# A change to a kernel

A Trainium2 kernel in Tile. Each change is traced through the code before it is run; then its result is given, and at the end why.

## The inputs

From the reference program:

~~~python
D_MODEL = 1024
BATCH = 1
SEQ = 512
DEPTH = 2
GRID_W = 64
CTX_LEN = 256
EPS = 1e-6
D_LRU = D_MODEL // 4
LRU_HEADS = 4
LRU_HEAD_DIM = D_LRU // LRU_HEADS
CONV_W = 4
LRU_C = 8.0
MLA_V = 64
MLA_NOPE = 64
MLA_ROPE = 32
MLA_QK = MLA_NOPE + MLA_ROPE
D_MLA = D_MODEL // 2
MLA_HEADS = D_MLA // MLA_V
Q_RANK = 3 * D_MODEL // 8
KV_RANK = D_MODEL // 4
ROPE_FREQS = MLA_ROPE // 4
ROPE_BASE = 10000.0
D_POOL = D_MODEL // 4
POOL_WINDOWS = (2, 4, 8, 16)
POOL_GROUPS = len(POOL_WINDOWS)
POOL_GROUP_DIM = D_POOL // POOL_GROUPS
D_MIX = D_LRU + D_MLA + D_POOL
IN_SPLITS = (D_LRU, 2 * D_LRU, 2 * D_LRU + Q_RANK, 2 * D_LRU + Q_RANK + KV_RANK,
             2 * D_LRU + Q_RANK + KV_RANK + MLA_ROPE)
D_IN = IN_SPLITS[-1] + D_POOL
D_FF = 4 * D_MODEL
Q_BLOCK = 128
kernel_name = "hybrid_rglru_mla_pool_diffusion_block"
F32 = jnp.float32
~~~

The reference program's inputs, by name, type and shape:

~~~text
x: float32 [1, 512, 1024]
c: float32 [1, 1024]
ctx: float32 [1, 256, 1024]
c_ctx: float32 [1024]
w_mod: float32 [2, 1024, 6144]
b_mod: float32 [2, 6144]
g_norm1: float32 [2, 1024]
g_norm2: float32 [2, 1024]
w_in: float32 [2, 1024, 1440]
conv_w: float32 [2, 4, 256]
conv_b: float32 [2, 256]
lru_w_a: float32 [2, 2, 4, 64, 64]
lru_b_a: float32 [2, 2, 256]
lru_w_x: float32 [2, 2, 4, 64, 64]
lru_b_x: float32 [2, 2, 256]
lru_lambda: float32 [2, 2, 256]
g_q_lat: float32 [2, 384]
w_uq: float32 [2, 384, 768]
g_kv_lat: float32 [2, 256]
w_ukv: float32 [2, 256, 1024]
g_qn: float32 [2, 96]
g_kn: float32 [2, 96]
w_pool: float32 [2, 4, 64, 64]
pool_scale: float32 [2, 256]
w_out: float32 [2, 1024, 1024]
w_ff1: float32 [2, 1024, 4096]
w_ff2: float32 [2, 4096, 1024]
~~~

## The kernel

This version passes the check below. Parts that the changes do not touch are left out, as marked.

~~~python
from contextlib import ExitStack
import numpy as np
import concourse.bass as bass
import concourse.tile as tile
from concourse import mybir
from concourse._compat import with_exitstack
F32 = mybir.dt.float32
F32R = mybir.dt.float32r
I32 = mybir.dt.int32
BF16 = mybir.dt.bfloat16
AF = mybir.ActivationFunctionType
ALU = mybir.AluOpType
AX = mybir.AxisListType
D = 1024
L = 512
C = 256
T = L + C
GAP = 2
TG = T + GAP
CTX = L + GAP
DEPTH = 2
# ... lines 22 to 27 left out
HEADS = 8
# ... lines 29 to 31 left out
D_FF = 4096
KD = D // 128
W = 776
NSK = 5
FLOW = (
# ... lines 37 to 43 stand in the diff
NGROUP = NCH // GF
# ... lines 45 to 50 stand in the diff
    "tb0 zkr f1 q0 de1 ka0 de0 q1 qz0 ro0 KP0 f1 qz1 q2 sc0 KS0 sc1 KB0 lg0 qz2 QP0 VA0 QP1 lg1 gz0 qe0 lo0 gz1 "
    "QS0 KD0 lo1 VA1 S0 KP1 QS1 S1 S2 KS1 S3 S4 X0 KB1 X1 F0 S5 S6 f1 S7 QP3 QP2 S8 KD1 QS3 X2 S9 QS2 KP2 S10 F1 "
    "S11 f1 F2 S12 X3 KS2 S13 X4 F3 S14 X5 S15 X6 F4 S16 F5 X7 QP5 S17 f1 KB2 F6 S18 S19 S20 QP4 S21 F7 X8 S22 "
    "QS4 VA2 F8 KD2 S23 KP3 VA3 S24 QS5 X9 f1 KS3 S25 X10 S26 S27 F9 X11 F10 F11 S28 E0 X12 S29 S30 QP7 S31 X13 "
    "E1 KB3 F12 f1 S32 S33 QP6 E2 S34 S35 X14 F13 QS6 X15 KD3 S36 E3 S37 E4 F14 f1 F15 S38 QS7 f1 X16 S39 E5 X17 "
# ... lines 56 to 71 left out
EARLY, LATE = (0, 1, 6, 7), (2, 3, 4, 5)
# ... lines 73 to 77 left out
def block_names():
    names = []
    for l in range(DEPTH):
# ... lines 81 to 86 left out
        names += [(l, "out", h, j) for h in range(2) for j in range(KD // 2)]
        names += [(l, "ff1", c) for c in range(NCH)]
        names += [(l, "ff2", g, m) for g in range(NGROUP) for m in range(KD)]
    return names
BLOCKS = block_names()
BLOCK_AT = {n: i for i, n in enumerate(BLOCKS)}
PRM = {}
_n = 0
for _name, _w in (("g1", 8), ("g2", 8), ("cw", 8), ("cb", 2), ("ba", 4), ("bx", 4), ("lam", 4), ("gq", 3), ("gkv", 2),
# ... lines 96 to 99 left out
CST_IDENT, CST_R, CST_SELK, CST_SELQ, CST_KR = 0, 128, 256, 258, 259
NCST = 260
class Weights:
    def __init__(self, K, order, loads, splits):
        self.K, self.order, self.loads, self.splits = K, order, loads, splits
# ... lines 105 to 111 stand in the diff
            raw = K.rawp.tile([128, 1024], F32, tag="raw", name="raw")
# ... lines 113 to 119 stand in the diff
                continue
            raw = self.raw.pop(name)
            hi = K.wp.tile([128, 1024], F32R, tag="w", name="whi")
            if name[2:] == ("kr",):
                nc.scalar.copy(hi, raw)
                r3, h3 = (t.rearrange("p (k m) -> p k m", k=KD)[:, :, 0:64] for t in (raw, hi))
                nc.vector.tensor_tensor(h3, r3, h3.bitcast(F32), ALU.subtract)
                self.parts[name] = (hi,)
                self.split += 1
                continue
            lo = K.wp.tile([128, 1024], F32R, tag="w", name="wlo")
            nc.scalar.copy(hi, raw)
            nc.vector.tensor_tensor(lo, raw, hi.bitcast(F32), ALU.subtract)
            self.parts[name] = (hi, lo)
            self.split += 1
    def get(self, name):
        if self.order is None:
# ... lines 137 to 143 stand in the diff
    def get_raw(self, name):
        if self.order is None:
            self.asked.append(name)
# ... lines 147 to 155 stand in the diff
    def __call__(self, *a, **k):
        return self
    def __getitem__(self, i):
        return self
# ... lines 160 to 164 left out
class Kernel:
    def __init__(self, tc, args, pools, order):
        self.tc, self.nc = tc, tc.nc
        (self.x0, self.wb, self.pw, self.prm_d, self.cst_d, self.tbl, self.cvec, self.out, self.xd, self.yd, self.kd, self.xp, self.cd, self.xf, self.hd) = args
        (self.cp, self.sp, self.rawp, self.wp, self.tp, self.rowp, self.pp) = pools
        self.w = Weights(self, order, 3, 2)
        self.fill = []
        self.layer = 0
        self.stage_name, self.before, self.within = None, [], []
    def slot(self, name, dt=F32):
        tag = "f" if name in FLOW[self.layer].split() else "s"
        return self.sp.tile([128, W], dt, tag=tag, name=name, bufs=NFLOW if tag == "f" else NSLOT)
    def tiny(self, n, name="ty", tag="ty"):
        return self.tp.tile([128, n], F32, tag=tag, name=name, bufs=16)
    def psA(self, name="pa"):
        return self.pp.tile([128, 1024], F32, tag="A", name=name, bufs=2)
    def psB(self, name="pb"):
        return self.pp.tile([128, 512], F32, tag="B", name=name, bufs=4)
    def par(self, l, name, i=0):
        at, w = PRM[name]
# ... lines 185 to 191 left out
    def move(self, what, out, in_):
        if PLACE[what][self.layer] == "s":
            return self.nc.scalar.copy(out, in_)
# ... lines 195 to 199 left out
        if e == "g":
            return self.nc.gpsimd.tensor_scalar(out, in_, scale, 0.0, ALU.mult, ALU.add)
        return self.nc.vector.tensor_scalar(out, in_, scale, None, ALU.mult)
    def plus(self, what, out, in_, bias):
# ... lines 204 to 217 stand in the diff
        self.tt(name + ".l", lo[:, 0:n], src[:, 0:n], hi[:, 0:n].bitcast(F32), ALU.subtract)
        return hi, lo
    def rsqrt(self, v, n, r=None, sign=1.0):
        nc = self.nc
        ln, y, a, b = (self.tiny(n, f"rs{i}") for i in range(4))
        r = self.tiny(n, "rs4") if r is None else r
# ... lines 224 to 229 left out
    def rsqrt_dve(self, v, n, r=None, sign=1.0):
        nc = self.nc
        i, g = (self.tp.tile([128, n], I32, tag="ty", name=f"ri{j}", bufs=16) for j in range(2))
# ... lines 233 to 235 left out
        for j in range(3):
            a, b = (self.tiny(n, f"rn{k}") for k in range(2))
            o = self.tiny(n, "rn2") if r is None or j < 2 else r
            f = sign if j == 2 else 1.0
            nc.vector.tensor_tensor(a, y, y, ALU.mult)
            nc.vector.scalar_tensor_tensor(b, a, -0.5 * f, v, ALU.mult, ALU.mult)
# ... lines 242 to 247 stand in the diff
            self.tc.keep_in_program_order(ins)
    def stage(self, name, tables=None):
        if self.w.order is None:
            return
        if name == self.stage_name:
            return
        self.stage_name = name
        self.before, self.within = self.within[-8:], []
        if tables:
            self.queue(self.nc.scalar.preload_act_table_set(tables))
            self.before, self.within = self.within, []
    def queue(self, ins):
        for p in self.before:
            self.tc.add_manual_dep(ins.ins, p.name, mybir.DependencyInfo(
                mybir.DependencyClass.NoSync, mybir.DependencyReason.DATA), reason="table set")
        self.within.append(ins.ins)
    def fn(self, out, in_, func, **kw):
        ins = self.nc.scalar.activation(out, in_, func, **kw)
        if self.w.order is not None:
            self.queue(ins)
    def run_fill(self, n=1):
        for _ in range(n):
            if self.fill:
                self.fill.pop(0)()
    def consts(self):
# ... lines 273 to 279 stand in the diff
        nc.gpsimd.dma_start(out=self.prm, in_=self.prm_d)
        self.ident = self.cst[:, 0:128]
        self.ones = cp.tile([128, 1], F32, name="ones")
        nc.vector.memset(self.ones, 1.0)
        cs = cp.tile([128, 16], F32, name="cs")
        self.fn(cs, self.cv, AF.Silu)
        self.stage("start", "natural_log_exp_and_others")
# ... lines 287 to 291 left out
        nc.vector.tensor_tensor(self.ct[:, :, 2:4], c3, self.ct[:, :, 0:2].bitcast(F32), ALU.subtract)
    def decay(self, l):
        nc = self.nc
        at = l * NPRM + PRM["lam"][0]
# ... lines 296 to 314 left out
    def mod_block(self, l, g, n, kk):
        nc = self.nc
        hi, lo = self.w.get((l, "mod", g, n, kk))
        if kk == 0:
            self.modps = self.psB("modps")
        ps = self.modps
        for j in range(2):
            for i, w in enumerate((hi, lo)):
# ... lines 323 to 339 left out
    def mod_rows(self, todo):
        nc = self.nc
        raw, acc = {}, {}
        items = [(l, g, h * 8 + i) for l, g, h in todo for i in range(8)]
        def load(at):
            l, g, i = items[at]
            raw[at] = self.rawp.tile([128, 1024], F32, tag="raw", name="modraw")
            self.load(raw[at], self.wb[BLOCK_AT[l, "modt", g * 16 + i]])
        def item(at):
            if self.cb is None:
                self.cb = [self.wp.tile([128, 1024], F32, tag="w", name=f"cb{v}") for v in range(2)]
                for v, c in enumerate(self.cb):
# ... lines 352 to 359 left out
            r = raw.pop(at)
            junk = self.sp.tile([128, 1024], BF16, tag="f", name="junk", bufs=NFLOW)
            nv = streams(l, g)
            for v, c in enumerate(self.cb[:nv]):
                nc.vector.scalar_tensor_tensor(junk, r, 1.0, c, ALU.mult, ALU.mult,
                                               accum_out=acc[l, g][:, v * 16 + i:v * 16 + i + 1])
            if i % 8 == 7:
                h = slice(i - 7, i + 1)
# ... lines 368 to 379 left out
        at = l * NPRM + PRM[f"g{which}"][0]
# ... lines 381 to 386 left out
    def square(self, k, x, n, pool=False):
        nc = self.nc
        def sq_of(o):
            if pool:
                nc.gpsimd.tensor_tensor(o[:, 0:n], x[:, 0:n], x[:, 0:n], ALU.mult)
            else:
                nc.scalar.activation(o[:, 0:n], x[:, 0:n], AF.Square)
# ... lines 394 to 396 left out
        else:
            sq = self.slot("sq")
            sq_of(sq)
            add = nc.vector if k == KD - 1 else self.at("sq.a")
            add.tensor_tensor(self.acc[:, 0:n], self.acc[:, 0:n], sq[:, 0:n], ALU.add)
    def scaled(self, k, x, s, sh, ctx):
        nc = self.nc
        hi, lo = self.slot("xh", F32R), self.slot("xl", F32R)
        if sh is not None:
            nc.gpsimd.tensor_copy(hi[:, L:CTX], sh[:, :, k])
            nc.gpsimd.tensor_tensor(lo[:, L:CTX], sh[:, :, k], hi[:, L:CTX].bitcast(F32), ALU.subtract)
        for v, a, b, e in ((0, 0, 0, L),) + (((1, L, CTX, C),) if ctx else ()):
            sc = s[:, v, k:k + 1]
            nc.scalar.activation(hi[:, b:b + e], x[:, a:a + e], AF.Copy, scale=sc)
            nc.vector.scalar_tensor_tensor(lo[:, b:b + e], x[:, a:a + e], sc, hi[:, b:b + e].bitcast(F32),
                                           ALU.mult, ALU.subtract)
        return hi, lo
    def token_sums(self, sq, cols, ps, at, step, nt, first, last):
        nc = self.nc
        n = cols.shape[1] if self.w.order is not None else 1
        for tt in range(nt):
            o = at + tt * step
            nc.tensor.matmul(ps[:, o:o + n], lhsT=sq[:, tt * 128:(tt + 1) * 128], rhs=cols, start=first, stop=last)
    def norm_sums(self, ctx):
        nc = self.nc
        nt = 6 if ctx else 4
        ps = self.psB("nsum")
        self.token_sums(self.acc, self.ones, ps, 0, 1, nt, True, True)
        v = self.tiny(nt)
        nc.vector.tensor_scalar(v, ps[:, 0:nt], 1.0 / D, EPS, ALU.mult, ALU.add)
        return self.rsqrt(v, nt)
    def spread(self, r, nt):
        nc = self.nc
        out = []
        for a, b in ((0, 4), (4, nt)):
# ... lines 432 to 437 left out
            out.append(ps)
        return out
    def norm_spread(self, r, ctx):
        nc = self.nc
        ps = self.spread(r, 6 if ctx else 4)
        rb = self.slot("rb")
        nc.gpsimd.memset(rb[:, L:CTX], 1.0)
        nc.scalar.copy(rb[:, 0:L], ps[0])
        if ctx:
            nc.scalar.copy(rb[:, CTX:TG], ps[1][:, 0:C])
        return rb
    def gemm_mod(self, ps, w, xs, ctx, hook=None, ks=KORD, shift=True):
        if ctx and not shift:
            segs = [(ps[:, 0:512], slice(0, 512)), (ps[:, CTX:TG], slice(CTX, TG))]
        elif ctx:
            segs = [(ps[:, 0:512], slice(0, 512)), (ps[:, 512:TG], slice(512, TG))]
        else:
            segs = [(ps[:, 256:512], slice(0, 256)), (ps[:, 512:CTX + 256], slice(256, CTX))]
        for at, k in enumerate(ks):
            if at == 4 and hook:
                hook()
            wk = [t[:, k * 128:(k + 1) * 128] for t in w]
            if len(wk) == 1:
                for i in range(2):
                    for p, c in segs:
                        self.nc.tensor.matmul(p, lhsT=wk[0], rhs=xs[k][i][:, c], start=k == 0 and i == 0,
                                         stop=k == KD - 1 and i == 1)
                continue
            self.mm3(wk, xs[k], [(p, slice(0, 128), c) for p, c in segs], k == 0, k == KD - 1)
    def scaled_out(self, ps, ctx, name="t"):
# ... lines 468 to 471 left out
        nc.vector.tensor_tensor(t[:, 0:n], ps[:, o:o + n], self.rb[:, 0:n], ALU.mult)
        return t
    def biased(self, t, dst, ctx, func=AF.Identity):
        nc = self.nc
        nc.scalar.activation(dst[0], t[:, 0:L], func, bias=t[:, L:L + 1])
        if ctx:
            nc.scalar.activation(dst[1], t[:, CTX:TG], func, bias=t[:, L + 1:L + 2])
    def in_tile(self, l, m, ctx, hook=None):
        w = self.w.get((l, "in", m))
        ps = self.psA("inps")
# ... lines 482 to 490 left out
    def lru_conv(self, l, i, t):
# ... lines 492 to 497 left out
        for a, b, e in ((0, 0, L), (CTX, L, C)):
            o = xc[:, b:b + e]
            if PLACE["conv"][l] == "s":
                nc.scalar.activation(o, xp[:, a:a + e], AF.Identity, scale=self.par(l, "cw", i), bias=self.par(l, "cb", i))
            else:
                nc.vector.tensor_scalar(o, xp[:, a:a + e], self.par(l, "cw", i), self.par(l, "cb", i), ALU.mult, ALU.add)
# ... lines 504 to 507 left out
    def lru_gates(self, l, i, xc, xcs, w):
        nc = self.nc
        st = []
        for d in range(2):
            gates = []
            for gate, bias in enumerate(("ba", "bx")):
                ps = self.psA("gps")
                at = ((d * 2 + gate) * 2 + i) * 128
                self.mm3([t[:, at:at + 128] for t in w], xcs,
                         [(ps[:, 0:512], slice(0, 128), slice(0, 512)), (ps[:, 512:T], slice(0, 128), slice(512, T))],
                         True, True)
                g = self.slot("gate")
                self.fn(g[:, 0:T], ps[:, 0:T], AF.Sigmoid, bias=self.par(l, bias, d * 2 + i))
                gates.append(g)
# ... lines 522 to 526 left out
            st.append([d, r, ig, th])
        return st
    def lru_decay(self, l, i, st):
        nc = self.nc
        for s in st:
# ... lines 532 to 535 left out
            nc.scalar.activation(a2[:, 0:T], r[:, 0:T], AF.Square)
            nc.vector.scalar_tensor_tensor(th[:, 0:T], a2[:, 0:T], 1.0, th[:, 0:T], ALU.add, ALU.mult)
    def lru_scan(self, st):
# ... lines 539 to 542 left out
        for d, a, ig, th in st:
# ... lines 544 to 553 left out
            hs.append(h)
# ... lines 555 to 562 left out
    def pool_mix(self, l, i, ps, ctx):
# ... lines 564 to 566 left out
        for v in range(2 if ctx else 1):
# ... lines 568 to 573 left out
            nc.scalar.activation(u[:, 8:8 + e], t[:, b:b + e], AF.Identity, bias=t[:, L + v:L + v + 1])
            inv = self.slot("inv")
            self.load(inv[:, 0:e], self.tbl[1 + i, :, (L if v else 0):(T if v else L)])
            def step(src, lo, hi, s, p0):
                o = self.slot("ps2")
                self.tt("pool", o[p0:128, lo:hi], src[p0:128, lo - s:hi - s], src[p0:128, lo + s:hi + s], ALU.add)
                return o
# ... lines 581 to 594 left out
    def pool_out(self, l, i, mixed, ctx):
        nc = self.nc
        ps = self.psA("plps")
        if i == 0:
            raw = self.rawp.tile([128, 1024], F32, tag="raw", name="pwraw")
# ... lines 600 to 618 left out
        ps = self.psB("lsum")
# ... lines 620 to 666 left out
    def key_rope(self, z, tk):
        nc = self.nc
        low = self.slot("krl")
# ... lines 670 to 674 left out
        ps = self.psB("krs")
# ... lines 676 to 685 left out
    def values(self, l, pp, half, kvn, w, vt):
        nc = self.nc
        ps = self.psA("vps")
# ... lines 689 to 694 left out
        for q in range(2):
            t = self.slot("vt", F32R)
            t4 = t[:, 0:T].rearrange("p (t f d) -> p t f d", t=3, f=4)
            src = ps[:, 0:T].rearrange("p (t f d) -> p t f d", t=3, f=4)[:, :, q * 2:q * 2 + 2, :]
# ... lines 699 to 717 left out
        ps = self.psB("kns")
# ... lines 719 to 762 left out
        ps = self.psB("qs")
# ... lines 764 to 769 left out
    def scores(self, q, k, qt, keys):
        nc = self.nc
        if keys == T:
            ps = self.psA("sc")
            segs = [(ps[:, 0:512], slice(0, 512)), (ps[:, 512:T], slice(512, T))]
        else:
            ps = self.psB("scc")
            segs = [(ps[:, 0:C], slice(L, T))]
        cq = slice(qt * 128, (qt + 1) * 128)
        self.mm3(q, k, [(p, cq, c) for p, c in segs], True, True)
# ... lines 780 to 789 left out
    def transposed(self, ps2, keys):
# ... lines 791 to 793 left out
        for kts in pieces:
            ps = self.psB("tp")
            for j, kt in enumerate(range(*kts)):
                if kt % 3 == 0:
                    pt.append((self.slot("pth", F32R), self.slot("ptl", F32R)))
# ... lines 799 to 802 left out
            for a, b in runs:
                kt = kts[0] + a
                hi, lo = pt[kt // 3]
                c = slice((kt % 3) * 256, (kt % 3 + b - a) * 256)
                self.move(f"t.c{kts[0] // 2 + (kts[0] // 2 > 1 or a)}", hi[:, c], ps[:, a * 256:b * 256])
                nc.vector.tensor_tensor(lo[:, c], ps[:, a * 256:b * 256], hi[:, c].bitcast(F32), ALU.subtract)
        return pt
    def weigh(self, h, pt, vt, keys, y, c0):
        nc = self.nc
        odd = h % 2
        ps = self.psB("pv")
        kts = range(6) if keys == T else range(4, 6)
        for kt in kts:
            i = kt if keys == T else kt - 4
            hi, lo = pt[i // 3]
            c = slice((i % 3) * 256, (i % 3 + 1) * 256)
# ... lines 819 to 822 left out
        own = slice(64, 128) if odd else slice(0, 64)
        other = slice(0, 64) if odd else slice(64, 128)
        t = self.slot("pvt")
        self.move("pv.c", t[own, 0:256], ps[other, 0:256])
        nc.vector.tensor_tensor(y[own, c0:c0 + 256], ps[own, 0:256], t[own, 0:256], ALU.add)
    def first_tiles(self):
        nc = self.nc
        s = self.cp.tile([128, 2, 8], F32, name="s0")
        X, self.xs, w, ps = [], [], [], [None, None]
        def half(h):
            for kk in range(4):
                self.mod_block(0, 0, 2 + h, kk)
                if kk == 0:
                    for k in range(h * 4, h * 4 + 4):
                        X.append(self.slot("x"))
# ... lines 838 to 840 left out
            ks = slice(h * 4, h * 4 + 4)
# ... lines 842 to 845 left out
            for k in range(h * 4, h * 4 + 4):
                self.xs.append(self.scaled(k, X[k], s, None, True))
        half(0)
        for i in range(2):
            w.append(self.w.get((0, "in", f"lx{i}")))
# ... lines 851 to 854 left out
        ct = self.rowp.tile([16, 128], F32, tag="rt", name="ct", bufs=2)
        nc.vector.tensor_copy(ct, pt[0:16, 0:128])
        nc.gpsimd.dma_start(out=self.cd.rearrange("v (k j) -> (v k) j", j=128), in_=ct)
        half(1)
        for i in range(2):
            for k in range(4, KD):
                self.gemm_mod(ps[i], w[i], self.xs, True, None, range(k, k + 1), False)
                if (i, k) == (0, NSK):
                    r = self.norm_sums(True)
                self.mod_block(0, 0, i, k - 4)
        self.rb = self.norm_spread(r, True)
        ts = [self.slot("t") for _ in range(2)]
        for p, t in zip(ps, ts):
            for a, b in ((0, L), (CTX, TG)):
                nc.vector.tensor_tensor(t[:, a:b], p[:, a:b], self.rb[:, a:b], ALU.mult)
# ... lines 870 to 872 left out
        nc.vector.tensor_tensor(st[:, :, 2:4], sh, st[:, :, 0:2].bitcast(F32), ALU.subtract)
        for k in range(KD):
# ... lines 875 to 879 left out
    def first_bias(self, w, ts, st):
        nc = self.nc
        pb = self.psB("bias")
        for i in range(2):
            for k in range(KD):
                for j in range(2):
                    nc.tensor.matmul(pb[0:4, i * 128:(i + 1) * 128], lhsT=st[:, k, :],
                                     rhs=w[i][j][:, k * 128:(k + 1) * 128],
                                     start=(k == 0 and j == 0), stop=(k == KD - 1 and j == 1))
        row = self.slot("row")
        nc.scalar.copy(row[0:4, 0:256], pb[0:4, 0:256])
# ... lines 891 to 895 left out
        for i, t in enumerate(ts):
            nc.vector.tensor_tensor(t[:, L:CTX], pt[:, i * 4:i * 4 + 2], b[:, i * 2:i * 2 + 2], ALU.add)
    def mixer(self, l):
        nc = self.nc
        self.layer = l
        last = l == DEPTH - 1
        ctx = not last
        n = T if ctx else L
        nt = 6 if ctx else 4
        ps, z, xc, xcs, mixed, gates, hs, ts = {}, {}, {}, {}, {}, {}, {}, {}
        vt, wp, st, qn, ys, soft, pts, one = {}, {}, {}, {}, {}, {}, {}, {}
        seq = [(h, j) for h in range(HEADS) for j in ((0, 1, 2) if ctx else (0, 1))]
        def tile_in(name):
            if name in ("lx0", "lx1") and l == 0:
                if name == "lx0":
                    one["first"] = self.first_tiles()
                    ts.update(enumerate(one["first"][1]))
                return
            hook = None
            if name == "lx1":
                def hook():
                    self.rb = self.norm_spread(one["r"], True)
            wide = name[:2] in ("lx", "kv", "kr")
            ps[name] = self.in_tile(l, name, ctx or wide, hook)
            if name == "lx0":
                one["r"] = self.norm_sums(True)
        def bias(i):
            if l == 0:
                self.first_bias(*one["first"])
        def out(i):
            if l:
                ts[i] = self.scaled_out(ps.pop(f"lx{i}"), True)
        def conv(i):
            xc[i] = self.lru_conv(l, i, ts.pop(i))
            xcs[i] = self.split("xc", xc[i], T)
# ... lines 931 to 934 left out
        def gate(i):
            self.stage(f"sig{l}")
            if i == 0:
                one["gw"] = self.w.get((l, "gate"))
# ... lines 939 to 947 left out
        def decay(i):
            self.stage(f"exp{l}")
# ... lines 950 to 959 left out
        def scan(i):
            self.stage(f"sqrt{l}")
            hs[i] = self.lru_scan(gates.pop(i))
        def lru_out(i):
            self.stage(f"gelu{l}")
            self.spill(l, i, self.lru_out(hs.pop(i), z["lg", i], n), n)
        def keys(p):
            wp[p] = self.w.get((l, "pair", p))
            st[p] = {"sq": self.key_part(l, p, one["kvn"], wp[p], one["kx"])}
# ... lines 969 to 974 left out
        def query(h):
            st[h // 2]["q", h % 2], st[h // 2]["sq", h % 2] = self.query_part(h, qn, wp[h // 2], ctx)
        def query_scale(h):
            st[h // 2]["r", h % 2] = self.query_scale(st[h // 2].pop(("sq", h % 2)), ctx, h < 2)
        def values(i):
            if i == 0:
                one["vw"] = self.w.get((l, "v"))
            self.values(l, i // 2, i % 2, one["kvn"], one["vw"], vt)
        def score(i):
            self.stage(f"att{l}", "natural_log_exp_and_others")
            h, j = seq[i // 2]
# ... lines 986 to 989 left out
        def turn(i):
            pts[i] = self.transposed([soft.pop(2 * i), soft.pop(2 * i + 1)], C if seq[i][1] == 2 else T)
        def weigh(i):
            h, j = seq[i]
# ... lines 994 to 996 left out
        def fill(k):
            if not last:
                self.run_fill(k)
        parts, wo, pss = {}, {}, {}
        segs = [(slice(0, 512), slice(0, 512)), (slice(512, T), slice(512, T))][:2 if ctx else 1]
        streams = ((0, 0, L), (1, L, C))[:2 if ctx else 1]
        def y_part(k):
            if k not in parts:
# ... lines 1005 to 1009 left out
                parts[k] = self.split("y" if k in LATE else "ye", y, n)
            return parts[k]
        def project(h, m, ks):
            half = (EARLY, LATE)[h]
            if (h, m) not in pss:
                if m % 2 == 0:
                    wo[h] = self.w.get((l, "out", h, m // 2))
                pss[h, m] = self.psA("wo"), wo[h]
            acc, w = pss[h, m]
            for k in ks:
                i = m % 2 * 4 + half.index(k)
                wk = [t[:, i * 128:(i + 1) * 128] for t in w]
                self.mm3(wk, y_part(k), [(acc[:, a], slice(0, 128), b) for a, b in segs], k == half[0], k == half[-1])
        def add_to(h, i, src):
# ... lines 1024 to 1026 left out
            self.load(x[:, 0:n], src[m, :, 0:n])
# ... lines 1028 to 1032 left out
        def early(i):
# ... lines 1034 to 1036 left out
        def late(m):
            project(1, m, LATE[:-1])
        steps = {"bi": bias, "ot": out, "cv": conv, "tb": tables, "pm": pool, "ga": gate, "kn": kv_norm, "ka": kv_apply,
                 "po": pool_out, "de": decay, "ro": rope, "qz": q_z, "qe": q_eps, "gz": gelu_z, "sc": scan, "lo": lru_out,
                 "KP": keys, "KS": key_sums, "KB": key_scale, "KD": key_done, "QP": query, "QS": query_scale,
                 "VA": values, "S": score, "X": turn, "F": weigh, "E": early, "L": late, "f": fill}
        for token in ORDER[l].split():
            if token in MIX_TILES:
                tile_in(token)
            elif token[0] == "z":
# ... lines 1047 to 1050 left out
        fill(len(self.fill))
        ff = self.ff = FeedForward(self, l)
        for i in range(KD):
# ... lines 1054 to 1056 left out
            elif (1, i) not in pss:
                project(1, i, LATE)
            ff.stream(i, add_to(1, i, self.xp[l]))
    def mod_items(self, l, g):
        items = []
        for nn in (nn for nn in range(4) if not by_rows(l, g, nn // 2)):
            for kk in range(4):
                items.append(lambda nn=nn, kk=kk: self.mod_block(l, g, nn, kk))
        return items
    def run(self):
        nc = self.nc
        self.mod, self.cl, self.cb = {}, {}, None
        self.consts()
        for g in (1, 2):
            self.fill += self.mod_items(0, g)
        self.fill += self.mod_rows([(0, g, h) for g in (1, 2) for h in range(2) if (g, h) != (2, 1) and by_rows(0, g, h)])
        self.mixer(0)
        self.fill += self.mod_rows([(0, 2, 1)] + [(1, g, h) for g in range(3) for h in range(2)])
        self.ff.run()
        self.mixer(1)
        self.ff.run()
class FeedForward:
    def __init__(self, K, l):
        self.K, self.nc, self.l = K, K.nc, l
        self.last = l == DEPTH - 1
        self.ctx = not self.last
        self.n = T if self.ctx else L
        self.nh = self.n // 2
        self.n1 = self.nh + 2
        self.s, self.sh = K.norm_scale(l, 2)
        self.xq = [None] * (KD // 2)
        self.z, self.h = {}, {}
# ... lines 1089 to 1095 stand in the diff
    def stream_ops(self, blocks, n, q):
        nc, sub = self.nc, ALU.subtract
        b11, b12, b21, b22 = blocks
        def part(p, src):
            q[p] = self.K.slot("xq", F32R)
            self.parts(q[p][:, 0:n], q[p][:, n:2 * n], src)
        t = {}
        for ps in ((5, 6), (7, 4)):
            s = self.K.slot("tt")
            for i, p in enumerate(ps):
                t[p] = s[:, i * n:(i + 1) * n]
        part(1, b11)
        part(2, b21)
        nc.gpsimd.tensor_tensor(t[5], b12, b11, sub)
        nc.gpsimd.tensor_tensor(t[6], b22, t[5], sub)
        part(6, t[6])
        part(5, t[5])
        nc.gpsimd.tensor_tensor(t[7], b22, b12, sub)
        nc.gpsimd.tensor_tensor(t[4], b21, t[6], sub)
# ... lines 1115 to 1157 stand in the diff
            nc.scalar.activation(z[:, c:c + e], x[:, t:t + e], AF.Copy, scale=self.s[:, v, m:m + 1])
        gap = z[:, 0:2 * self.n1].rearrange("p (h c) -> p h c", h=2)[:, :, self.nh:self.n1]
        sh = self.sh[:, :, m].unsqueeze(1) if self.ctx else self.sh[:, 0, m:m + 1].unsqueeze(1)
        nc.gpsimd.tensor_copy(gap, sh.to_broadcast([128, 2, 2]))
        K.square(m, x, self.n)
        if i % 2:
            j = i // 2
            n1 = self.n1
            z1, z2 = self.z.pop(j), self.z.pop(j + KD // 2)
# ... lines 1167 to 1175 stand in the diff
        rb = K.slot("rb")
        gap = rb[:, 0:2 * self.n1].rearrange("p (h c) -> p h c", h=2)[:, :, self.nh:self.n1]
        nc.gpsimd.memset(gap, 1.0)
        for c, e, v, t in self.pieces(2):
            nc.scalar.copy(rb[:, c:c + e], ps[v][:, t - v * L:t - v * L + e])
        self.rb = rb
    def load_hidden(self, c):
        K, n = self.K, self.n
        z = K.slot("hz")
        K.load(z[:, 0:n], K.hd[self.l, c, :, 0:n])
        hi, lo = K.slot("hh", F32R), K.slot("hl", F32R)
        self.parts(hi[:, 0:n], lo[:, 0:n], z[:, 0:n])
        self.h[c] = hi, lo
    def second(self, g, m):
        K, nc = self.K, self.nc
        w = K.w.get((self.l, "ff2", g, m))
        ps = K.psA("f2")
        segs = [(ps[:, 0:512], slice(0, 128), slice(0, 512))]
        if self.ctx:
# ... lines 1195 to 1201 stand in the diff
            nc.vector.scalar_tensor_tensor(x[:, a:a + e], ps[:, a:a + e], gate[:, v, 8 + m:9 + m], x[:, a:a + e],
                                           ALU.mult, ALU.add)
        if g + 1 < NGROUP:
            return
        if self.last:
            nc.sync.dma_start(out=K.out[m], in_=x[:, 0:L])
        else:
            K.xs[m] = K.scaled(m, x, K.s1, K.sh1, True)
            K.square(m, x, T)
            nc.gpsimd.dma_start(out=K.xd[m], in_=x[:, 0:L])
    def run(self):
        K = self.K
        fills = len(K.fill)
        early = min(fills, 20)
# ... lines 1216 to 1241 stand in the diff
            K.load(self.x[m][:, 0:self.n], K.xf[self.l, m, :, 0:self.n])
        ticks = (NGROUP - 1) * KD
        for g in range(NGROUP):
            for i, m in enumerate(KORD):
                if g + 1 == NGROUP and i == 0 and not self.last:
                    K.s1, K.sh1 = K.norm_scale(self.l + 1, 1)
                    K.xs = [None] * KD
                self.second(g, m)
                if g + 1 < NGROUP:
                    self.load_hidden(GROUPS[g + 1][i])
                    fill(early + (fills - early) * (g * KD + i + 1) // ticks)
            for c in GROUPS[g]:
# ... lines 1254 to 1297 stand in the diff
    global _ORDER
    if _ORDER is None:
        k = Kernel(FAKE, (FAKE,) * 15, (FAKE,) * 7, None)
        k.run()
        _ORDER = k.w.asked
    return _ORDER
@with_exitstack
# ... lines 1305 to 1312 stand in the diff
    pp = ctx.enter_context(tc.tile_pool(name="ps", bufs=2, space=bass.MemoryType.PSUM))
    dp = ctx.enter_context(tc.tile_pool(name="dram", bufs=1, space=bass.MemoryType.DRAM))
    xd = dp.tile([KD, 128, L], F32, name="xd")
    yd = dp.tile([DEPTH, 4, 128, T], F32, name="yd")
    kd = dp.tile([DEPTH, NPAIR, 2, T], F32, name="kd")
    xp = dp.tile([DEPTH, KD, 128, T], F32, name="xp")
    cd = dp.tile([2, D], F32, name="cd")
    xf = dp.tile([DEPTH, KD, 128, T], F32, name="xf")
    hd = dp.tile([DEPTH, NCH, 128, T], F32, name="hd")
    k = Kernel(tc, args + (xd, yd, kd, xp, cd, xf, hd), (cp, sp, rawp, wp, tp, rowp, pp), weight_order())
    k.run()
def _tables():
# ... lines 1325 to 1338 left out
    for i, w in enumerate(WINDOWS):
# ... lines 1340 to 1357 left out
def _layout(i):
# ... lines 1359 to 1361 left out
    for l in range(DEPTH):
# ... lines 1363 to 1371 left out
        for m in MIX_TILES:
# ... lines 1373 to 1378 left out
            wb[BLOCK_AT[l, "in", m]] = _rows(cols, KD)
        gate = wb[BLOCK_AT[l, "gate"]]
        for d in range(2):
            for g, name in enumerate(("lru_w_a", "lru_w_x")):
# ... lines 1383 to 1394 left out
        for h, ks in enumerate((EARLY, LATE)):
            rows = np.concatenate([i["w_out"][l][k * 128:(k + 1) * 128] for k in ks])
            for j in range(KD // 2):
                wb[BLOCK_AT[l, "out", h, j]] = np.concatenate(
                    [_rows(rows[:, m * 128:(m + 1) * 128], 4) for m in KORD[2 * j:2 * j + 2]], axis=1)
        for c in range(D_FF // 128):
            wb[BLOCK_AT[l, "ff1", c]] = _rows(i["w_ff1"][l][:, c * 128:(c + 1) * 128], KD)
        for g, cs in enumerate(GROUPS):
            rows = np.concatenate([i["w_ff2"][l][c * 128:(c + 1) * 128] for c in cs])
            for m in range(KD):
                wb[BLOCK_AT[l, "ff2", g, m]] = _rows(rows[:, m * 128:(m + 1) * 128], GF)
# ... lines 1406 to 1414 left out
        put("cb", i["conv_b"][l])
# ... lines 1416 to 1426 left out
    x0 = np.zeros((KD, 128, T), np.float32)
    x0[:, :, :L] = i["x"][0].T.reshape(KD, 128, L)
    x0[:, :, L:] = i["ctx"][0].T.reshape(KD, 128, C)
    cvec = np.stack([i["c"][0].reshape(KD, 128), i["c_ctx"].reshape(KD, 128)], axis=-1).transpose(1, 0, 2).reshape(128, 16)
# ... lines 1431 to 1433 left out
def kernel(**inputs):
# ... lines 1435 to 1440 left out
    for name, a in _layout({k: np.asarray(v) for k, v in inputs.items()}):
        arrays[f"in_{name}_dram"] = a
        args.append(nc.dram_tensor(f"in_{name}_dram", a.shape, _mybir.dt.from_np(a.dtype), kind="ExternalInput").ap())
    args.append(nc.dram_tensor("out_0_dram", (KD, 128, L), F32, kind="ExternalOutput").ap())
# ... lines 1445 to 1449 left out
~~~

## The check

Each version is built for the chip and then run in the instruction-level simulator with its race detector on. The run must end, and the outputs must be finite and agree with the reference within bounds. A version can fail by a data race, a semaphore race, a deadlock, NaN or inf, wrong values, a read of memory that it has not written, or a refusal by the build. The simulator fills memory that was never written with NaN and refuses most reads of bytes that still belong to an earlier tile. Tile gives a tile its slot at its first write; tiles of one tag take their slots in the order in which the code first writes them, while other ready work may be reordered; a deadlock over slots is found when the kernel is built. The race detector takes semaphore waits and drains, with what follows from them, as order. Queue order serves between TensorE's matmuls and transposes, except in the row-tile case below; on another engine it does not order a compute instruction's write after an earlier compute instruction's read, whatever the distance. It also counts as data races, when nothing orders them, two engines on one PSUM bank and 32-partition quadrant, reads included; two matmuls from different row tiles of one tiling mode into one bank and quadrant; and two Pool instructions in which different Q7 cores both read or both write the same 16 partitions, the cores being counted from each operand's start partition. A wait on an engine's compute instruction covers its earlier compute instructions. Most reads of SBUF or PSUM bytes last written under another tensor's name are refused, padding included.

## Change 1, to the kernel above

~~~diff
--- before.py
+++ after.py
@@ -37,7 +37,7 @@
     "a2 acc gate inv knsq latn lsq mix p ps2 pth ptl pvt qlh qll rb t th u yh ylru z xz ya yb rr hz xr tt",
     "a2 gate latn lsq lxp mxl p ps2 pth ptl pvt qlh qll row sq t th u yl ylru z xz ya yb rr hz xr tt",
 )
-NSLOT, NFLOW = 29, 18
+NSLOT, NFLOW = 29, 17
 NCH = D_FF // 128
 UNITS = NCH // 2
 GF = 8
@@ -45,6 +45,7 @@
 GROUPS = tuple(tuple(u + h * UNITS for u in range(g * GF // 2, (g + 1) * GF // 2) for h in range(2)) for g in range(NGROUP))
 KORD = tuple(j + h * KD // 2 for j in range(KD // 2) for h in range(2))
 FIRST, LATER = (1, 2, 6, 5, 7), (3, 4)
+SUMS, HIGH, LOW = 7, 6, 5
 MIX_TILES = ("lx0", "lx1", "pu0", "pu1", "kv0", "kv1", "kr", "q0", "q1", "q2", "lg0", "lg1")
 ORDER = (
     "lx0 lx1 ot1 f2 bi0 ot0 pu0 cv0 cv1 pm0 f1 pu1 ga0 f2 kv0 f4 po0 f1 pm1 kv1 zkv0 zkv1 f4 ga1 kr po1 f1 kn0 "
@@ -105,7 +106,7 @@
         self.at = self.loaded = self.split = 0
         self.raw, self.parts = {}, {}
         self.asked = []
-    def advance(self, at):
+    def advance(self, at, splits):
         K, nc = self.K, self.K.nc
         while self.loaded < min(len(self.order), at + 1 + self.loads):
             name = self.order[self.loaded]
@@ -113,7 +114,7 @@
             K.load(raw, K.wb[BLOCK_AT[name]])
             self.raw[name] = raw
             self.loaded += 1
-        while self.split < min(self.loaded, at + 1 + self.splits):
+        while self.split < min(self.loaded, at + 1 + splits):
             name = self.order[self.split]
             if name[1] == "ff1":
                 self.split += 1
@@ -137,7 +138,7 @@
             self.asked.append(name)
             return (FAKE,) if name[2:] == ("kr",) else (FAKE, FAKE)
         assert self.order[self.at] == name, (self.order[self.at], name)
-        self.advance(self.at)
+        self.advance(self.at, self.splits)
         self.at += 1
         self.loads = 3
         return self.parts.pop(name)
@@ -147,9 +148,12 @@
             return FAKE
         assert self.order[self.at] == name, (self.order[self.at], name)
         self.loads = 1 if self.order[min(self.at + 4, len(self.order) - 1)][1] == "ff1" else 3
-        self.advance(self.at)
+        self.advance(self.at, 0)
         self.at += 1
         return self.raw.pop(name)
+    def ahead(self, splits):
+        if self.order is not None:
+            self.advance(self.at - 1, splits)
 class Fake:
     def __getattr__(self, name):
         return self
@@ -204,14 +208,16 @@
         if PLACE[what][self.layer] == "s":
             return self.nc.scalar.activation(out, in_, AF.Identity, bias=bias)
         return self.nc.vector.tensor_scalar(out, in_, bias, None, ALU.add)
-    def mm3(self, lhs, rhs, segs, first, last):
+    def mm3(self, lhs, rhs, segs, first, last, pin=False):
         nc = self.nc
         (lh, ll), (rh, rl) = lhs, rhs
         passes = ((lh, rh), (lh, rl), (ll, rh))
         for i, (a, b) in enumerate(passes):
             for ps, ca, cb in segs:
-                nc.tensor.matmul(ps, lhsT=a[:, ca], rhs=b[:, cb],
-                                 start=first and i == 0, stop=last and i == 2)
+                ins = nc.tensor.matmul(ps, lhsT=a[:, ca], rhs=b[:, cb],
+                                       start=first and i == 0, stop=last and i == 2)
+                if pin:
+                    self.pin(ins)
     def split(self, name, src, n):
         hi, lo = self.slot(name + "h", F32R), self.slot(name + "l", F32R)
         self.move(name + ".h", hi[:, 0:n], src[:, 0:n])
@@ -242,6 +248,9 @@
             nc.vector.scalar_tensor_tensor(o, b, 1.5 * f, y, ALU.add, ALU.mult)
             y = o
         return y
+    def pin(self, ins):
+        if self.w.order is not None:
+            self.tc.keep_in_program_order(ins)
     def load(self, out, in_):
         ins = self.nc.sync.dma_start(out=out, in_=in_)
         if self.w.order is not None:
@@ -273,7 +282,7 @@
         nc, cp = self.nc, self.cp
         self.cv = cp.tile([128, 16], F32, name="cv")
         self.load(self.cv, self.cvec)
-        self.w.advance(-1) if self.w.order is not None else None
+        self.w.advance(-1, self.w.splits) if self.w.order is not None else None
         self.cst = cp.tile([128, NCST], F32, name="cst")
         self.prm = cp.tile([128, DEPTH * NPRM], F32, name="prm")
         nc.gpsimd.dma_start(out=self.cst, in_=self.cst_d)
@@ -1089,7 +1098,11 @@
         self.rb = None
         self.pieces = lambda g: [(0, self.nh, 0, 0), (self.nh + g, L - self.nh, 0, self.nh)] + (
             [(L + g, C, 1, L)] if self.ctx else [])
-        self.jobs = [Hidden(self, u) for u in range(UNITS)]
+        jobs = [Hidden(self, u) for u in range(UNITS)]
+        self.uses = []
+        for job, prev in zip(jobs + [None], [None] + jobs):
+            new = [(job, p) for p in FIRST] if job else []
+            self.uses += new[:1] + ([(prev, p) for p in LATER] if prev else []) + new[1:]
     def parts(self, hi, lo, src):
         self.nc.scalar.copy(hi, src)
         self.nc.vector.tensor_tensor(lo, src, hi.bitcast(F32), ALU.subtract)
@@ -1115,43 +1128,26 @@
         part(7, t[7])
         part(3, b22)
         part(4, t[4])
-    def weight_ops(self, names, w):
-        nc, K = self.nc, self.K
-        a, t = [], {}
-        def part(p, src):
-            w[p] = K.wp.tile([128, 1024], F32R, tag="w", name="wo")
-            self.parts(w[p][:, 0:512], w[p][:, 512:1024], src)
-        def begin():
-            for name in names:
-                r = K.w.get_raw(name)
-                a.extend([r[:, 0:512], r[:, 512:1024]])
-            for ps in ((7, 6), (3,)):
-                s = K.rawp.tile([128, 512 * len(ps)], F32, tag=f"ws{len(ps)}", name="ws", bufs=1)
-                for i, p in enumerate(ps):
-                    t[p] = s[:, i * 512:(i + 1) * 512]
-            nc.vector.tensor_tensor(t[7], a[0], a[2], ALU.subtract)
-            nc.gpsimd.dma_start(out=a[2], in_=a[3], accum_op=ALU.add)
-            part(1, a[0])
-        def second():
-            nc.vector.tensor_tensor(t[6], a[2], a[0], ALU.subtract)
-            part(6, t[6])
-        def third():
-            nc.vector.tensor_tensor(t[3], a[1], t[6], ALU.subtract)
-            part(7, t[7])
-        return [begin, lambda: part(2, a[1]), second, lambda: part(5, a[2]), third, lambda: part(3, t[3]),
-                lambda: part(4, a[3])]
+    def stage(self, at):
+        K, nc = self.K, self.nc
+        for lead, step in ((SUMS + 1, "begin"), (SUMS, "sums"), (HIGH, "high"), (LOW, "low")):
+            i = at + lead
+            if 0 <= i < len(self.uses):
+                job, p = self.uses[i]
+                if step != "begin" or p == 1:
+                    getattr(job, step)(p)
     def product(self, ps, p, w, n, start):
         for k in range(KD // 2):
             wh, wl = (w[p][:, h * 512 + k * 128:h * 512 + (k + 1) * 128] for h in range(2))
             xh, xl = self.xq[k][p][:, 0:n], self.xq[k][p][:, n:2 * n]
             for j, (a, b) in enumerate(((wh, xh), (wh, xl), (wl, xh))):
-                self.nc.tensor.matmul(ps, lhsT=a, rhs=b, start=start and k == 0 and j == 0,
-                                      stop=k == KD // 2 - 1 and j == 2, skip_group_check=True)
+                ins = self.nc.tensor.matmul(ps, lhsT=a, rhs=b, start=start and k == 0 and j == 0,
+                                            stop=k == KD // 2 - 1 and j == 2, skip_group_check=True)
+                if k == 0 and j == 0:
+                    self.K.pin(ins)
     def stream(self, i, x):
         K, nc = self.K, self.nc
         m = KORD[i]
-        if i == 0:
-            self.head = list(self.jobs[0].prep)
         nc.gpsimd.dma_start(out=K.xf[self.l, m, :, 0:self.n], in_=x[:, 0:self.n])
         z = self.z[m] = K.slot("xz")
         for c, e, v, t in self.pieces(2):
@@ -1167,9 +1163,8 @@
             q = self.xq[j] = {}
             self.stream_ops((z1[:, 0:n1], z1[:, n1:2 * n1], z2[:, 0:n1], z2[:, n1:2 * n1]), n1, q)
         if i >= KD - 2:
-            for step in self.head[:4 if i == KD - 2 else None]:
-                step()
-            del self.head[:4]
+            for at in range(-SUMS - 1, -3) if i == KD - 2 else range(-3, 0):
+                self.stage(at)
     def norm_spread(self, r):
         K, nc = self.K, self.nc
         ps = K.spread(r, self.n // 128)
@@ -1195,7 +1190,7 @@
             segs.append((ps[:, 512:T], slice(0, 128), slice(512, T)))
         for j, c in enumerate(GROUPS[g]):
             wk = [t[:, j * 128:(j + 1) * 128] for t in w]
-            K.mm3(wk, self.h[c], segs, j == 0, j == GF - 1)
+            K.mm3(wk, self.h[c], segs, j == 0, j == GF - 1, j == 0)
         x = self.x[m]
         gate = K.mod[self.l, 2].rearrange("p (v j) -> p v j", v=2)
         for v, a, e in ((0, 0, L), (1, L, C))[:2 if self.ctx else 1]:
@@ -1216,26 +1211,28 @@
         def fill(upto):
             while fills - len(K.fill) < upto:
                 K.run_fill()
-        prev = None
-        for i, job in enumerate(self.jobs + [None]):
-            nxt = list(self.jobs[i + 1].prep) if i + 1 < len(self.jobs) else (
-                [lambda c=c: self.load_hidden(c) for c in GROUPS[0]] if job else [])
-            seq = [(job, p) for p in FIRST] if job else []
-            late = [(prev, p) for p in LATER] if prev else []
-            seq = seq[:1] + late + seq[1:]
-            for at, (jb, p) in enumerate(seq):
-                jb.do(p)
-                if i == 0 and p == 6:
-                    r = K.norm_sums(self.ctx)
-                if i == 0 and p == 7:
-                    self.norm_spread(r)
-                upto = -(-len(nxt) // (len(seq) - at))
-                for step in nxt[:upto]:
-                    step()
-                del nxt[:upto]
-            if job:
-                fill(early * (i + 1) // UNITS)
-            prev = job
+        later, groups = [], list(GROUPS[0])
+        for at, (job, p) in enumerate(self.uses):
+            job.mm(p)
+            self.stage(at)
+            if p == FIRST[-1]:
+                fill(early * (job.u + 1) // UNITS)
+            now, later = later, []
+            job.evacuate(p, later)
+            for step in now:
+                step()
+            if job.u == 0 and p == 6:
+                r = K.norm_sums(self.ctx)
+            if job.u == 0 and p == 7:
+                self.norm_spread(r)
+            if job.u == UNITS - 1 and p in (1, 2, 6, 5):
+                for c in groups[:2]:
+                    self.load_hidden(c)
+                del groups[:2]
+            if at >= len(self.uses) - LOW:
+                K.w.ahead(1 if at < len(self.uses) - 2 else 2)
+        for step in later:
+            step()
         self.x = {}
         for m in KORD:
             self.x[m] = K.slot("xr")
@@ -1254,44 +1251,76 @@
                 del self.h[c]
 class Hidden:
     def __init__(self, ff, u):
-        self.ff, self.u, self.w = ff, u, {}
-        self.prep = ff.weight_ops([(ff.l, "ff1", c) for c in (u, u + UNITS)], self.w)
-    def do(self, p):
+        self.ff, self.u, self.w, self.src = ff, u, {}, {}
+    def begin(self, p):
         ff, K, nc = self.ff, self.ff.K, self.ff.nc
+        a = self.a = []
+        for c in (self.u, self.u + UNITS):
+            r = K.w.get_raw((ff.l, "ff1", c))
+            a.extend([r[:, 0:512], r[:, 512:1024]])
+        self.src = {1: a[0], 2: a[1], 4: a[3], 5: a[2]}
+        self.sum(7, a[0], a[2])
+        nc.gpsimd.dma_start(out=a[2], in_=a[3], accum_op=ALU.add)
+    def sum(self, p, a, b):
+        K = self.ff.K
+        t = self.src[p] = K.rawp.tile([128, 512], F32, tag="ws", name="ws", bufs=4)
+        K.pin(K.nc.vector.tensor_tensor(t, a, b, ALU.subtract))
+    def sums(self, p):
+        a = self.a
+        if p == 6:
+            self.sum(6, a[2], a[0])
+        elif p == 3:
+            self.sum(3, a[1], self.src[6])
+    def high(self, p):
+        K = self.ff.K
+        self.w[p] = K.wp.tile([128, 1024], F32R, tag="w", name="wo")
+        K.pin(K.nc.scalar.copy(self.w[p][:, 0:512], self.src[p]))
+    def low(self, p):
+        K, w = self.ff.K, self.w[p]
+        K.pin(K.nc.vector.tensor_tensor(w[:, 512:1024], self.src[p], w[:, 0:512].bitcast(F32), ALU.subtract))
+    def mm(self, p):
+        ff, K = self.ff, self.ff.K
         n = ff.n1
         if p == 1:
             self.bank = K.psA("f1")
-            self.ya, self.yb = K.slot("ya"), K.slot("yb")
-        b1, b3 = self.bank[:, 0:n], self.bank[:, 512:512 + n]
         if p == 2:
             self.other = K.psB("f1")
-        ps = {2: self.other[:, 0:n] if p == 2 else None, 5: b3, 3: b3}.get(p, b1)
-        ff.product(ps, p, self.w, n, p in (1, 2, 5))
-        half = slice(0, n), slice(n, 2 * n)
+        b1, b3 = self.bank[:, 0:n], self.bank[:, 512:512 + n]
+        self.ps = {2: self.other[:, 0:n] if p == 2 else None, 5: b3, 3: b3}.get(p, b1)
+        ff.product(self.ps, p, self.w, n, p in (1, 2, 5))
+    def evacuate(self, p, later):
+        ff, K = self.ff, self.ff.K
+        n, ps = ff.n1, self.ps
+        copy = K.nc.scalar.copy
         if p == 1:
-            nc.scalar.copy(self.ya[:, half[0]], ps)
+            self.ya, self.yb = K.slot("ya"), K.slot("yb")
+        (a0, a1), (b0, b1) = ([y[:, 0:n], y[:, n:2 * n]] for y in (self.ya, self.yb))
+        def op(*a):
+            K.pin(K.nc.vector.tensor_tensor(*a))
+        if p == 1:
+            K.pin(copy(a0, ps))
         elif p == 6:
-            nc.scalar.copy(self.ya[:, half[1]], ps)
+            K.pin(copy(a1, ps))
         elif p == 5:
-            nc.scalar.copy(self.yb[:, half[1]], ps)
+            K.pin(copy(b1, ps))
         elif p == 2:
-            nc.vector.tensor_tensor(self.ya[:, half[0]], ps, self.ya[:, half[0]], ALU.add)
+            op(a0, ps, a0, ALU.add)
         elif p == 7:
-            nc.vector.tensor_tensor(self.yb[:, half[1]], ps, self.yb[:, half[1]], ALU.add)
+            op(b1, ps, b1, ALU.add)
         elif p == 3:
-            nc.vector.tensor_tensor(self.ya[:, half[1]], ps, self.ya[:, half[1]], ALU.add)
-            nc.vector.tensor_tensor(self.ya[:, 0:2 * n], self.ya[:, 0:2 * n], ff.rb[:, 0:2 * n], ALU.mult)
-            self.out(self.u, self.ya)
+            op(a1, ps, a1, ALU.add)
+            op(self.ya[:, 0:2 * n], self.ya[:, 0:2 * n], ff.rb[:, 0:2 * n], ALU.mult)
+            later.append(lambda: self.out(self.u, self.ya))
         else:
-            nc.vector.tensor_tensor(self.yb[:, half[0]], ps, ff.rb[:, half[0]], ALU.mult)
-            nc.vector.tensor_tensor(self.yb[:, half[1]], self.yb[:, half[1]], ff.rb[:, half[1]], ALU.mult)
-            self.out(self.u + UNITS, self.yb)
+            op(b0, ps, ff.rb[:, 0:n], ALU.mult)
+            op(b1, b1, ff.rb[:, n:2 * n], ALU.mult)
+            later.append(lambda: self.out(self.u + UNITS, self.yb))
     def out(self, c, y):
         ff, K, nc = self.ff, self.ff.K, self.ff.nc
         r = K.slot("rr")
         for at, e, v, t in ff.pieces(2):
-            nc.scalar.activation(r[:, t:t + e], y[:, at:at + e], AF.Relu, bias=y[:, ff.nh + v:ff.nh + v + 1])
-        nc.scalar.activation(r[:, 0:ff.n], r[:, 0:ff.n], AF.Square)
+            K.pin(nc.scalar.activation(r[:, t:t + e], y[:, at:at + e], AF.Relu, bias=y[:, ff.nh + v:ff.nh + v + 1]))
+        K.pin(nc.scalar.activation(r[:, 0:ff.n], r[:, 0:ff.n], AF.Square))
         nc.scalar.dma_start(out=K.hd[ff.l, c, :, 0:ff.n], in_=r[:, 0:ff.n])
 _ORDER = None
 def weight_order():
@@ -1305,8 +1334,8 @@
 def hybrid_backbone_kernel(ctx: ExitStack, tc, *args):
     nc = tc.nc
     cp = ctx.enter_context(tc.tile_pool(name="const", bufs=1))
-    sp = ctx.enter_context(tc.tile_pool(name="slots", bufs=47))
-    rawp = ctx.enter_context(tc.tile_pool(name="raw", bufs=5))
+    sp = ctx.enter_context(tc.tile_pool(name="slots", bufs=46))
+    rawp = ctx.enter_context(tc.tile_pool(name="raw", bufs=6))
     wp = ctx.enter_context(tc.tile_pool(name="wts", bufs=10))
     tp = ctx.enter_context(tc.tile_pool(name="tiny", bufs=32))
     rowp = ctx.enter_context(tc.tile_pool(name="rows", bufs=2))
~~~

### Trace

1. Diff, in order:
- `NFLOW` 18→17: one slot fewer under tag "f".
- `SUMS, HIGH, LOW`: lead constants.
- `advance(at, splits)`, `get`, `get_raw` (splits 0), `ahead`: loads and splits, tags "raw" and "w".
- `mm3(..., pin)` and `Kernel.pin`: call `keep_in_program_order`.
- `consts`: passes the new argument.
- `FeedForward.uses`: flat list of products.
- `weight_ops` becomes `stage`; `product` pins its first matmul; `stream` runs stages -8..-1.
- `second`: pins group j == 0.
- `run`: product, stage, fill, evacuation, deferred `out`.
- `Hidden`: begin/sum/sums/high/low/mm/evacuate; "ws" becomes one tag, 4 bufs of [128,512].
- Pools: slots 46, raw 6.

2. The `uses` list. Job 0 gives (0,1)=0, 2=1, 6=2, 5=3, 7=4. Then (1,1)=5, (0,3)=6, (0,4)=7, (1,2)=8, (1,6)=9, (1,5)=10, (1,7)=11, (2,1)=12. For j≥1, (j,1)=7j-2, (j,7)=7j+4; (j,3)=7j+6, (j,4)=7j+7. The last pass has `job` None, so it adds (15,3)=110 and (15,4)=111. No None job enters the list, and 112 = 16·7.

3. Is each stage run once, after its sources exist? Stream covers -8..-4 at i=6 and -3..-1 at i=7, and `run` covers 0..111. Job 0: begin at -8, high(1) at -6, low(1) at -5, sums(6) at -5, sums(3) at -1. Job j with b=7j-2: begin b-8, sums(6) b-3, sums(3) b+1 (b for job 15), reading `self.src[6]` made at b-3. The last low falls on at=106. Every `src[p]` exists before high(p), and every `w[p]` is whole five steps before `mm(p)`.

4. Do the values match the old ones? `self.sum(7, a[0], a[2])` reads a[2] before the accumulating DMA is issued, as before. Then t6=a2−a0 and t3=a1−t6; src 1, 2, 4, 5 are a0, a1, a3, a2. Same formulas. The DMA stays on gpsimd, where the Trainium skill places accumulation. Its ordering against the read and later reads of a[2] is a tracked tile dependency.

5. Does "ws" with 4 bufs deadlock? t7 lives b-8..b+1, t6 b-3..b+1 (read by sum 3), t3 b+1..b+3, the next t7 starts at b-1. At b+1 the live ones are t7, t6, t3 and the next t7: exactly 4. Job 0 at step -1 has the same four. The next t6 starts at b+4, after t6 and t3 are done. It fits with nothing spare.

6. Tag "w", 10 bufs. High(at+6) follows mm(at), so at..at+6 are at most 7 tiles, plus two `cb` in layer 0: 9. At the start, uses 0..5 are 6, plus the `wo` pair and `cb`: 10. At the end, step 107 leaves uses 108..111 (4), and `ahead(1)` adds one hi/lo pair; `ahead(2)` at 110 makes four ff2 tiles against one pending use. `ahead` uses `self.at - 1`, so with 1 it splits order[self.at], the first ff2. ff1 entries are skipped by the split loop. Fits.

7. Tag "raw", 6 bufs. At begin(j+1), step 7j-3, job j still holds two (last read: low(j,4) at 7j+2), job j+1 two, one is prefetched: 5. The mod_rows fill adds its own. At begin(15), step 95, `loads` is 3, so ff2 loads bring the count to 7. Is that a cycle? The seventh load waits for job 14's first raw, freed once sums(14,3) at step 97 has run. That sum needs job 14's raws, t6, a "ws" slot and earlier vector work, the fill's unpinned mod read included, none of which needs the waiting load. The load itself is on sync; behind it stand only other sync loads and, in layer 1, the output stores, wanted later. A waiting mod load is released by the vector reads of an already loaded mod tile, which are not pinned, or, behind waiting weight loads, by the pinned reads of the older job's raws. The lines of `mod_rows` fixing its prefetch depth are left out; what is printed gives no cycle.

8. Tag "s", 29 slots: `xq` holds 28 (7·4). `load_hidden` takes hh and hl. After (15,1), 4 are free plus 1: two hidden chunks take 4. After 2, 6 and 5 the totals are 8 of 9, 12 of 13, 16 of 17. Eight chunks in all, `groups` emptied. Their `hd` stores are from jobs 0..3, long issued.

9. Tag "f", 17: in the loop ya/yb of two jobs (4), rb, rr, junk, hz; then 8 xr. Well below 17. The mixer's peak cannot be formed, since many of its allocations are left out.

10. PSUM: can a product overwrite unread sums? `mm(at)` then `evacuate(at)` stand in one iteration, and the next write to b1, such as p=6 after p=1, follows. Fill between the two occurs only at p=7. Banks j and j+1 fill the two "A" bufs, and job j's is released at (j,4), before (j+2,1). Starts stay at 1, 2 and 5, on separate banks. Bank sharing across engines is tracked by tile dependencies.

11. Deferred `out`: (j,3) appends and the next step runs it; the final `later` is drained after the loop. `self` in the closure is the job, so ya and yb are right. `rb` is written at (0,7), before its first read at (0,3).

12. Can pinning form a cycle? ACT pins: high, evacuation copies, `out`; DVE pins: sums, lows, evacuations; PE: first matmuls. Each waits only on earlier program lines, on slots counted in steps 5 to 9 or on PSUM banks. `K.pin` takes the builder's return, just as `load` does. The order-collecting pass skips it.

13. Weight order: both passes run the same calls, and `out` blocks are fetched at even m, before the ff1 requests at i=6. The assert holds.

14. Space: raw +4096, ws 6144→8192, slots −3104: +3040 bytes per partition. The named pools give 46·3104 + 24576 + 8192 + 40960 = 216512, against 213472 in the passing version; the const tiles are partly left out, so the total cannot be closed.

15. Forecast: the riskiest access is the seventh raw load at begin(15), closed by the `sums(14,3)` read that needs nothing behind it. What remains open is the 3040 bytes and the mixer with 17 "f" slots. No fault follows from the printed lines, so a pass is expected.

Verdict before the run: it passes the check (chance of passing: 77 in 100).

### Result

The version passed the check.

## Why change 1 passed

A near version deadlocked:

~~~text
DeadlockException: Deadlock detected!
Tile modraw_5096 (needed by I-5097, InstDMACopy from kernel.py::252) is waiting for a slot of tag 'raw' of pool 'raw' (bufs=5); all of that tag's slots are held by raw_4849, raw_4967, raw_4969, raw_5086, raw_5088.
If the tiles on a line above must be live at the same time, raise bufs= for their tag or give some of them another tag.
  line 1469, in kernel: with _tile.TileContext(nc, schedule_with_timeline_sim=True) as tc:
~~~

From that version to this one (the hunks that bear on the fault; 2 others are left out):

~~~diff
--- before.py
+++ after.py
@@ -38,5 +38,5 @@
     "a2 gate latn lsq lxp mxl p ps2 pth ptl pvt qlh qll row sq t th u yl ylru z xz ya yb rr hz xr tt",
 )
-NSLOT, NFLOW = 29, 18
+NSLOT, NFLOW = 29, 17
 NCH = D_FF // 128
 UNITS = NCH // 2
@@ -107,5 +107,5 @@
         self.raw, self.parts = {}, {}
         self.asked = []
-    def advance(self, at):
+    def advance(self, at, splits):
         K, nc = self.K, self.K.nc
         while self.loaded < min(len(self.order), at + 1 + self.loads):
@@ -115,5 +115,5 @@
             self.raw[name] = raw
             self.loaded += 1
-        while self.split < min(self.loaded, at + 1 + self.splits):
+        while self.split < min(self.loaded, at + 1 + splits):
             name = self.order[self.split]
             if name[1] == "ff1":
@@ -149,7 +149,10 @@
         assert self.order[self.at] == name, (self.order[self.at], name)
         self.loads = 1 if self.order[min(self.at + 4, len(self.order) - 1)][1] == "ff1" else 3
-        self.advance(self.at)
+        self.advance(self.at, 0)
         self.at += 1
         return self.raw.pop(name)
+    def ahead(self, splits):
+        if self.order is not None:
+            self.advance(self.at - 1, splits)
 class Fake:
     def __getattr__(self, name):
@@ -1227,4 +1230,6 @@
                     self.load_hidden(c)
                 del groups[:2]
+            if at >= len(self.uses) - LOW:
+                K.w.ahead(1 if at < len(self.uses) - 2 else 2)
         for step in later:
             step()
@@ -1330,6 +1335,6 @@
     nc = tc.nc
     cp = ctx.enter_context(tc.tile_pool(name="const", bufs=1))
-    sp = ctx.enter_context(tc.tile_pool(name="slots", bufs=47))
-    rawp = ctx.enter_context(tc.tile_pool(name="raw", bufs=5))
+    sp = ctx.enter_context(tc.tile_pool(name="slots", bufs=46))
+    rawp = ctx.enter_context(tc.tile_pool(name="raw", bufs=6))
     wp = ctx.enter_context(tc.tile_pool(name="wts", bufs=10))
     tp = ctx.enter_context(tc.tile_pool(name="tiny", bufs=32))
~~~

The place nearest to breaking is tag "raw". In the near version the load of `modraw_5096` waits for a slot while five raw tiles hold all of `bufs=5`. The message names the holders but not the instructions that keep them; likely they are weight tiles, two jobs' ff1 pairs plus a prefetched block, since `begin` for one job runs before `low` of the previous job's product 4 and both keep their `raw` views.

Of the lines that differ, the one that changes the message's count is `rawp = ctx.enter_context(tc.tile_pool(name="raw", bufs=6))`. With five holders, a sixth slot lets the mod tile land, so the fill can go on. A [128, 1024] F32 tile costs 4096 bytes per partition; `NFLOW` 17 gives back one 776-column slot, 3104 bytes.

The same diff also sets `self.advance(self.at, 0)` in `get_raw` and adds `K.w.ahead(...)`, which moves the splitting of ff2 blocks, and so the release of their raw tiles, to the end of the products. No run separates these edits from the sixth buffer. The rule is the message's own: tiles of one tag that must live together need that many `bufs`; the build finds the cycle.

On a chip. No chip run of this version is shown, and a pass in the simulator leaves that open.

The trace in hindsight. Step 7 decided it: it singled out tag "raw", the tag on which the near version deadlocked, and found no cycle with six.

Step 6 holds: the mixer fetches the `wo` pair at even m and uses it again at the next odd m, so its count of 10 is an upper bound, since the pair may already be free.

Step 7 is false in its count of 5 for every `begin` before the last. At `begin(14)`, step 88, `self.order[self.at + 4]` is already an ff2 block, so `loads` is 3 there: job 13's two, job 14's two, job 15's two and one ff2 block make 7. That seventh load waits for `sums(13,3)` at step 90, by the same argument as at `begin(15)`.

Step 8 is false in its spare slot for layer 1. `rb` is not in the second `FLOW` string, so there it takes an "s" slot beside the 28 of `xq`, and the hidden chunks take 4 of 4, 8 of 8, 12 of 12 and 16 of 16. They still fit.

Step 7 rested partly on the left-out prefetch lines of `mod_rows`, and steps 9 and 14 on left-out allocations. The pass settles those doubts: 17 "f" slots suffice, and the 3040 added bytes per partition fit.

To carry over. When a change holds weight tiles across two overlapping jobs, count every tile of that tag live at once, including those that interleaved fill work takes, against `bufs`.
